# A change to a kernel

A Trainium2 kernel in raw Bass. Each change is traced through the code before it is run; then its result is given, and at the end why.

## The inputs

From the reference program:

~~~python
D_MODEL = 1024
BATCH = 1
SEQ = 256
DEPTH = 1
MEM_LEN = 256
DA_HEADS = 8
DA_HEAD_DIM = 64
DA_QK = DA_HEADS * 2 * DA_HEAD_DIM
DA_V = DA_HEADS * 2 * DA_HEAD_DIM
Q_BLOCK = 128
SSD_EXPAND = 2
SSD_INNER = SSD_EXPAND * D_MODEL
SSD_HEAD_DIM = 64
SSD_HEADS = SSD_INNER // SSD_HEAD_DIM
SSD_GROUPS = 4
SSD_HEADS_PER_GROUP = SSD_HEADS // SSD_GROUPS
SSD_STATE = 128
SSD_CONV = 4
SSD_CHUNK = 128
SSD_CONV_DIM = SSD_INNER + 2 * SSD_GROUPS * SSD_STATE
XA_HEADS = 4
XA_HEAD_DIM = D_MODEL // XA_HEADS
D_FF = 2816
N_BRANCH = 2
IN_SIZES = (DA_QK, DA_QK, DA_V, SSD_INNER, SSD_CONV_DIM, SSD_HEADS, N_BRANCH * D_MODEL)
IN_WIDTH = DA_QK + DA_QK + DA_V + SSD_INNER + SSD_CONV_DIM + SSD_HEADS + N_BRANCH * D_MODEL
NORM_EPS = 1e-6
SUBLN_EPS = 1e-5
HY_WIDTH = 512
HY_ORDER = 2
SHORT_CONV = 3
FILTER_EMB = 33
FILTER_HIDDEN = 64
DECAY_TARGET = 1e-2
FAST_DECAY = 0.3
SLOW_DECAY = 1.5
MIN_DECAY = math.log(DECAY_TARGET) / SLOW_DECAY
MLA_HEADS = 8
QK_NOPE = 64
V_DIM = 64
def setup_inputs(seed=0):
    out = dict(first_inputs(seed))
    for name, value in second_inputs(seed + 1).items():
        if name != "x":
            out[name + "_2"] = value
    return out
def setup_inputs(seed=0):
    import zlib
    import numpy as np
    out = dict(_drawn_inputs(seed))
    spreads = {}
    factors = {'ffn1_pre_g': 3.074,
     'ffn1_post_g': 4.753,
     'mix_post_g': 4.131,
     'b_gate': 8.0,
     'da_lambda_q1': 8.0,
     'da_subln_g': 6.563,
     'ssd_conv_b': 4.035,
     'ssd_norm_g': 5.479,
     'xa_pre_g': 4.973,
     'xa_post_g': 4.904,
     'mem_norm_g': 3.29,
     'ffn2_pre_g': 7.162,
     'ffn2_post_g': 8.0,
     'g_norm_2': 8.0,
     'b_gate_2': 21.402,
     'b_short_2': 8.0,
     'b_f1_2': 8.0,
     'freq_1_2': 8.0,
     'b_f2_2': 8.0,
     'freq_2_2': 8.0,
     'hy_bias_2': 5.097,
     'g_cq_2': 64.0,
     'w_uq_2': 3.772,
     'g_ckv_2': 64.0,
     'g_qn_2': 64.0,
     'g_kn_2': 64.0}
    for name, (base, spread) in spreads.items():
        noise = np.random.default_rng([zlib.crc32(name.encode()), seed]).standard_normal(out[name].shape)
        drawn = base * np.exp(spread * noise) if base else spread * noise
        out[name] = __import__('jax').numpy.asarray(drawn.astype(out[name].dtype))
    for name, factor in factors.items():
        out[name] = (out[name] * factor).astype(out[name].dtype)
    return out
~~~

## The kernel

This version passes the check below. Parts that the changes do not touch are left out, as marked.

~~~python
import math
from contextlib import ExitStack
import numpy as np
import concourse.bass as bass
from concourse import mybir
F32 = mybir.dt.float32
F32R = mybir.dt.float32r
I32 = mybir.dt.int32
ALU = mybir.AluOpType
ACT = mybir.ActivationFunctionType
AX = mybir.AxisListType
P = 128
SEQ = 256
TOK = SEQ // P
D = 1024
KD = D // P
D_FF = 2816
FF_TILES = D_FF // P
# ... lines 19 to 30 left out
HY = 512
# ... lines 32 to 37 left out
Q_LORA, KV_LORA = 384, 256
# ... lines 39 to 43 left out
BLOCK = 2048
RING = 3
STAGES = 3
TURN = 3
assert RING == STAGES == TURN
PAIRS = FF_TILES // 2
PAIR_TURNS = PAIRS - 3
W_IN_AT = {"q": 0, "k": 1024, "v": 2048, "z": 3072, "xbc": 5120, "dt": 8192, "gate": 8224}
W_IN2_AT = {"hy": 0, "z_hy": 1536, "cq": 2048, "ckv": 2432, "rope": 2688, "z_at": 2720, "gate": 3232}
def weight_blocks():
    out = []
    def add(stage, w, cols, kt=KD, row=0):
        out.append((stage, w, row, kt, cols))
    def ffn(n):
# ... lines 58 to 62 left out
    def plain(stage, w, at, n, width=256, kt=KD):
# ... lines 64 to 93 left out
    for half in range(2):
# ... lines 95 to 99 left out
def down_at(n, c):
    return FIRST[f"ffn{n}"] + (3 * c + 3 if c < PAIRS - 1 else 3 * PAIRS - 1)
def hy_at(i):
    return FIRST["hy"] + i if i < 4 else FIRST["steps"] + i - 4
# ... lines 104 to 114 stand in the diff
                    ("ssd_norm_g", 16), ("b_gate_2", 16), ("w_short_2", 36), ("b_short_2", 12), ("g_cq_2", 3),
                    ("g_ckv_2", 2)]:
    COLS[_name] = (sum(v[1] for v in COLS.values()), _len)
# ... lines 118 to 124 left out
POST_SSQ = [4, 9, 14, 18]
FIRST_PARTS, SECOND_PARTS = 2, 2
LINE = 64 / 1024
LAST_DOWN = {1: (((256, 256), False), ((256, 256), True), ((384, 128), False)),
# ... lines 129 to 135 left out
SPLIT_FROM = 1
# ... lines 137 to 145 left out
def shape_constants():
# ... lines 147 to 156 left out
    even, odd = s[0::2], s[1::2]
    low = w[0:P]
# ... lines 159 to 178 left out
def program(nc, a, out):
    with ExitStack() as ctx:
        def sb(name, shape, dt=F32, scope=ctx):
            return scope.enter_context(nc.sbuf_tensor("sb_" + name, shape, dt))
        sems = {}
        def S(name):
            if name not in sems:
                sems[name] = ctx.enter_context(nc.semaphore("s_" + name))
            return sems[name]
# ... lines 188 to 195 left out
        post_ssq = sb("post_ssq", [P, TOK, 4])
        post_sum = sb("post_sum", [P, TOK])
        ssd_ssq = sb("ssd_ssq", [P, TOK, SSD_GROUPS])
        w_raw = [sb(f"w_raw{i}", [P, BLOCK]) for i in range(RING)]
        w_hi = [sb(f"w_hi{i}", [P, BLOCK], F32R) for i in range(STAGES)]
        w_lo = [sb(f"w_lo{i}", [P, BLOCK], F32R) for i in range(STAGES)]
        x = sb("x", [P, TOK, D])
        newton = sb("newton", [P, 3, 16])
        hT_hi = sb("hT_hi", [P, KD, SEQ], F32R)
        hT_lo = sb("hT_lo", [P, KD, SEQ], F32R)
        square = sb("square", [P, 6 * P])
        ident, upper, strict, causal = square[:, 0:P], square[:, P:2 * P], square[:, 2 * P:3 * P], square[:, 3 * P:]
# ... lines 208 to 218 left out
        def place(at, name, shape, dt=F32):
            with ExitStack() as here:
                places[0] += 1
                if at:
                    sb(f"before{places[0]}", [P, int(at * 256)], F32, here)
                return sb(name, shape, dt, here)
        post_g = place(100, "post_g", [P, D])
        zeros = place(48, "zeros", [P, 512])
        ffn = {}
        for n in (1, 2):
            ffn[n] = {
                "xn": place(16, f"ffn{n}_xn", [P, TOK, D]),
                "gate": place(16, f"ffn{n}_gate", [P, 2, SEQ]),
                "act": place(18, f"ffn{n}_act", [P, 2, SEQ]),
                "hi": place(24 + LINE, f"ffn{n}_hi", [P, 2, SEQ], F32R),
# ... lines 234 to 240 stand in the diff
        mem_hi = place(82, "mem_hi", [P, KD, SEQ], F32R)
        mem_lo = place(90, "mem_lo", [P, KD, SEQ], F32R)
# ... lines 243 to 245 left out
        mem_rb = place(98, "mem_rb", [P, SEQ])
        late_hi = place(32, "late_hi", [P, KD, SEQ], F32R)
        late_lo = place(40, "late_lo", [P, KD, SEQ], F32R)
        xa_k = place(0, "xa_k", [P, KD, SEQ])
# ... lines 250 to 318 left out
        half = [[place(0, "half00", [P, 2, HY]), place(4, "half01", [P, 2, HY])],
                [place(64, "half10", [P, 2, HY]), place(100, "half11", [P, 2, HY])]]
# ... lines 321 to 330 left out
        cq = place(32, "cq", [P, TOK, Q_LORA])
# ... lines 332 to 361 left out
        banks = [ctx.enter_context(nc.psum_tensor(f"bank{i}", [P, 512], F32)) for i in range(8)]
        block_done, w_hi_in, w_lo_in = S("block_done"), S("w_hi_in"), S("w_lo_in")
        w_landed = [S(f"w_landed{i}") for i in range(RING)]
        bank_full = [S(f"bank_full{i}") for i in range(8)]
        bank_read = [S(f"bank_read{i}") for i in range(8)]
        fills = {}
        used = [0] * 8
        filled = [0] * 8
        def full(eng, key, turn=0):
            bank, _, n, b = fills[key]
            if b is None:
                eng.wait_ge(bank_full[bank], n)
            else:
                eng.wait_ge(block_done, b + 1 + TURN * turn)
            return banks[bank]
        def read(ins, key):
            ins.then_inc(bank_read[fills[key][0]], 1)
        def wait_read(eng, key, turn=0):
            eng.wait_ge(bank_read[fills[key][0]], fills[key][1] + turn)
        block = ctx.enter_context(nc.Block())
        @block.tensor
        def _(pe):
            def claim(key, bank, b=None):
                if used[bank]:
                    pe.wait_ge(bank_read[bank], used[bank])
                used[bank] += 1
                if b is None:
                    filled[bank] += 1
                fills[key] = (bank, used[bank], filled[bank], b)
                return banks[bank]
            def claim_turns(keys, bank, b, turn):
                pe.wait_ge(bank_read[bank], used[bank] + turn)
                for i, key in enumerate(keys):
                    used[bank] += 1
                    fills[key] = (bank, used[bank], filled[bank], b + TURN * i)
                return banks[bank]
            def ends(ins, key):
                ins.then_inc(bank_full[fills[key][0]], 1)
            def product(o, a_hi, a_lo, b_hi, b_lo, first, last):
                pe.matmul(o, a_hi, b_hi, start=first, stop=False)
                pe.matmul(o, a_hi, b_lo, start=False, stop=False)
                return pe.matmul(o, a_lo, b_hi, start=False, stop=last)
# ... lines 404 to 430 left out
            def feature_block(key, b, tiles, a_hi, a_lo, kt=KD, width=256, bank=None, at=0, last=True, ready=None, between=None):
                if b != SPLIT_FROM:
                    pe.wait_ge(w_lo_in, b + 1 - SPLIT_FROM)
                o = claim(key, b % 3 if bank is None else bank, b if last else None)
                mm = feature_products(o, b, tiles, a_hi, a_lo, kt, width, at, ready, between, key)
                if last:
                    mm.then_inc(block_done, 1)
                else:
                    ends(mm, key)
            def token_block(key, b, width, a_hi, a_lo, bank=None, ready=None):
                hi, lo = weights(b, KD, width)
# ... lines 442 to 464 left out
            def last_block(key, b, a_hi, a_lo, at=None):
                hi, lo = weights(b, KD, 256)
# ... lines 467 to 473 left out
                mm.then_inc(block_done, 1)
# ... lines 475 to 490 left out
            def x_added(i_post):
                def landed(t, half):
                    if t or half == 0:
                        pe.wait_ge(S("x_ready"), X_READY[i_post] - 2 + t + t * half)
                return landed
            def root_turn(n):
                pe.wait_ge(S("root"), n)
                if n == 1:
                    pe.wait_ge(S("ident_in"), 16)
                o = claim(f"rb{n}", 3)
                for t in range(TOK):
                    mm = turn(o[:, t * P:(t + 1) * P], xr[:, t:t + 1].to_broadcast([P, P]))
# ... lines 503 to 509 stand in the diff
            def mem_ready(k):
                if k % 4 == 0:
                    pe.wait_ge(S("mem_lo"), k // 4 + 1)
            def norm_turn(n, src, turns):
# ... lines 514 to 521 left out
            def norm_done(n):
                first = [group[0] for group in columns_of(n)]
                def ready(k):
                    if k in first:
                        wait_read(pe, f"norm{n}.{first.index(k)}")
                return ready
            def first_block():
# ... lines 529 to 531 left out
                for k in range(KD):
                    pe.wait_ge(S("x_odd" if k % 2 else "x_even"), k // 2 + 1)
                    if k % (KD // FIRST_PARTS) == 0:
                        part = k // (KD // FIRST_PARTS)
                        pe.wait_ge(w_landed[0] if part == FIRST_PARTS - 1 else S(f"part_landed0.{part}"), 16)
# ... lines 537 to 539 left out
                mm.then_inc(block_done, 1)
            def second_ready(k):
                if k == 0:
                    pe.wait_ge(S("x_lo"), 1)
                    pe.wait_ge(S("part_lo"), 1)
                elif k == KD // SECOND_PARTS:
                    pe.wait_ge(S("x_lo"), 2)
# ... lines 547 to 552 stand in the diff
                        if b == 0:
# ... lines 554 to 605 stand in the diff
            o, ready = claim("dt", FIRST["dt"] % 3, FIRST["dt"]), norm_done(2)
            for k in range(KD):
                ready(k)
                mm = product(o[0:SSD_HEADS, 0:SEQ], hi[:, k, :], lo[:, k, :], hT_hi[:, k, :], hT_lo[:, k, :],
                             k == 0, k == KD - 1)
            mm.then_inc(block_done, 1)
# ... lines 612 to 795 left out
            def filter_spectrum(j, bank):
                n, i = divmod(j, 4)
                if j == 0:
                    pe.wait_ge(S("folded"), 6)
                    pe.wait_ge(S("dft_f_in"), 16)
                o = claim(f"spec{n}.{i}", bank)
                src = kfil[:, i, 2 * n * HY:(2 * n + 1) * HY] if i < 2 else kdif[:, i - 2, n, :]
                ends(pe.matmul(o[:], dft_f[:, i, :], src, start=True, stop=True), f"spec{n}.{i}")
# ... lines 804 to 876 left out
            up = FIRST["ffn2"]
            for i in range(6):
                filter_taps(i, (3, 4, 5, 6, up % 3, (up + 1) % 3)[i])
            raw_turn(4, x_added(2))
# ... lines 881 to 892 stand in the diff
            token_block("cq1", FIRST["cq_rope"], P + QK_ROPE, sec_hi, sec_lo)
            for i in range(4):
                feature_block(f"zz{i}", FIRST["z_hy"] + i, 2, hT_hi, hT_lo, ready=None if i else norm_done(6))
                if i == 2:
                    pe.wait_ge(S("c_ready"), 4)
                    for k in range(5):
                        if k % 2 == 0:
                            o = claim(f"cT{k // 2}", 3 + k // 2)
                        for t in range(TOK):
                            src = cq[:, t, k * P:(k + 1) * P] if k < 3 else ckv[:, t, (k - 3) * P:(k - 2) * P]
# ... lines 903 to 907 left out
            def token_wide(key, b, kt, width, a_hi, a_lo, at):
                hi, lo = weights(b, kt, width)
# ... lines 910 to 916 left out
                mm.then_inc(block_done, 1)
# ... lines 918 to 1007 left out
            for i in range(MLA_HEADS + 2):
# ... lines 1009 to 1026 left out
                if i >= 8:
                    wide_out(f"hyo{i - 8}", FIRST["hy_out"] + i - 8, hy_hi, hy_lo, ((0, 1), (2, 6))[i - 8],
                             None if i == 9 else hy_ready,
                             between=(lambda: at_turn(3, 7)) if i == 9 else lambda: mla_turn(7))
# ... lines 1031 to 1046 left out
            for half in range(2):
                hi, lo = weights(FIRST["out"] + half, KD // 2, 512)
# ... lines 1049 to 1055 left out
                mm.then_inc(block_done, 1)
# ... lines 1057 to 1059 left out
        def _(act):
            rounded = [SPLIT_FROM]
            def round_block(b, turn=0):
# ... lines 1063 to 1069 stand in the diff
                last = part == SECOND_PARTS - 1
                act.wait_ge(w_landed[1] if last else S(f"part_landed1.{part}"), 16)
                act.activation(w_hi[1][:, c], w_raw[1][:, c], ACT.Copy).then_inc(w_hi_in if last else S("part_hi"), 1)
                rounded[0] = SPLIT_FROM + 1
# ... lines 1074 to 1079 left out
            def copy(key, dst, src):
                read(act.activation(dst, src, ACT.Copy), key)
            def two(bank):
                return bank[:].rearrange("p (t c) -> p t c", t=2)
            def norm_squares(src, junk):
                act.activation(junk[:, 0, :], src[:, 0, :], ACT.Square, accum_out=ssq[:, 0:1]).then_inc(S("norm_ssq"), 1)
# ... lines 1086 to 1091 left out
            def post_gain(i, name):
                if i:
                    act.wait_ge(S("x_ready"), X_READY[i - 1] - 1)
                act.dma_start(post_g[:], a[name].partition_broadcast(P)[:, 0, :]).then_inc(S("post_g_in"), 16)
            def ffn_part(n):
                f = ffn[n]
                def gate(j, turn=0):
                    act.wait_ge(S("ffn_pre"), FF_TILES * (n - 1) + j + 1 + 2 * turn)
                    act.activation(f["gate"][:, j % 2, :], f["gate"][:, j % 2, :], ACT.Silu).then_inc(S("ffn_gate"), 1)
                def high(j, turn=0):
                    if j >= 2:
# ... lines 1103 to 1108 stand in the diff
                copy(f"rb{n}", f["rb"][:], o[:, 0:SEQ])
                gate(0)
                high(0)
# ... lines 1112 to 1117 stand in the diff
                    act.dma_start(mem_T[:].rearrange("p k c -> p (k c)"), a["memT"]).then_inc(S("memT_in"), 16)
                gate(2)
                after(up_at(n, 2))
                high(2)
# ... lines 1122 to 1127 stand in the diff
                    act.wait_ge(S("mem_in"), 16)
                    norm_squares(mem_xn, mem_junk)
                with act.Fori(0, PAIR_TURNS) as turn:
                    b = up_at(n, 4) + STAGES
                    gate(4, turn)
                    round_block(b, turn)
                    high(4, turn)
# ... lines 1135 to 1140 stand in the diff
                    o = full(act, "mem_rb")
                    copy("mem_rb", mem_rb[:], o[:, 0:SEQ])
                    act.wait_ge(S("cols_in"), 16)
                def mem_high(side):
                    act.wait_ge(S("mem_n"), 4 * side + 4)
                    k = slice(4 * side, 4 * side + 4)
                    act.activation(mem_hi[:, k, :], mem_T[:, k, :], ACT.Copy).then_inc(S("mem_hi"), 1)
                gate(FF_TILES - 2)
                after(up_at(n, FF_TILES - 2))
                high(FF_TILES - 2)
                after(down_at(n, PAIRS - 2))
# ... lines 1152 to 1167 stand in the diff
            def out_part(stage, key, i_post):
                for i in range(3):
                    o = full(act, f"{key}{i}")
                    act.wait_ge(S("post_ssq"), POST_SSQ[i_post - 1] + i)
                    for t in range(TOK):
                        ins = act.activation(post_tmp[:, t * 256:(t + 1) * 256], o[:, t * 256:(t + 1) * 256], ACT.Square,
                                             accum_out=post_ssq[:, t, i:i + 1])
                    ins.then_inc(S("post_ssq"), 1)
                    after(FIRST[stage] + i)
                for t in range(TOK):
                    o = full(act, f"{key}3.{t}")
                    act.wait_ge(S("post_ssq"), POST_SSQ[i_post - 1] + 3 + t)
                    act.activation(post_tmp[:, t * 256:(t + 1) * 256], o[:, 0:256], ACT.Square,
                                   accum_out=post_ssq[:, t, 3:4]).then_inc(S("post_ssq"), 1)
# ... lines 1182 to 1184 left out
            act.wait_ge(S("zeros"), 1)
            act.activation(ffn[1]["gate"][:, 0, :], zeros[:, 0:SEQ], ACT.Silu)
            act.wait_ge(S("first_g_in"), 16)
            for k in range(0, KD, 2):
                act.wait_ge(S(f"xT_in{k // (KD // FIRST_PARTS)}"), 16)
                act.activation(hT[:, k, :], hT[:, k, :], ACT.Copy, scale=first_g[:, k:k + 1]).then_inc(S("x_even"), 1)
# ... lines 1191 to 1557 left out
            def mla_exps(h):
# ... lines 1559 to 1562 left out
                for q in range(2):
                    ins = act.activation(m_p[:, h % 2, q, :], o[:, q * SEQ:(q + 1) * SEQ], ACT.Exp, bias=m_st[:, 1, q:q + 1],
                                         scale=m_rs[:, q * MLA_HEADS + h:q * MLA_HEADS + h + 1],
                                         accum_out=m_sum[:, q, h:h + 1])
# ... lines 1567 to 1580 left out
            for i in range(MLA_HEADS + 2):
# ... lines 1582 to 1605 left out
                if i in (4, 6, 8, 9):
                    c = (i - 3) // 2
                    wait_read(act, f"aT{c}")
                    act.activation(at_hi[:, c, :], z_at[:, c, :], ACT.Copy).then_inc(S("at_hi"), 1)
# ... lines 1610 to 1612 left out
            for i in range(4):
# ... lines 1614 to 1616 left out
                act.activation(hT_hi[:, 2 * i:2 * i + 2, :], mg2[:, 2 * i:2 * i + 2, :], ACT.Copy).then_inc(S("fin_hi"), 1)
            after(NBLOCK - 1)
        @block.vector
        def _(dve):
            step = [0]
            def link(ins):
                step[0] += 1
                ins.then_inc(S("vector_step"), 1)
                dve.wait_ge(S("vector_step"), step[0])
            ts, tt, stt = dve.tensor_scalar, dve.tensor_tensor, dve.scalar_tensor_tensor
            def f32(t):
                return t.bitcast(F32)
# ... lines 1629 to 1635 stand in the diff
                last = part == SECOND_PARTS - 1
                dve.wait_ge(w_hi_in if last else S("part_hi"), 1)
                tt(w_lo[1][:, c], w_raw[1][:, c], f32(w_hi[1][:, c]), ALU.subtract).then_inc(w_lo_in if last else S("part_lo"), 1)
                lowered[0] = SPLIT_FROM + 1
# ... lines 1640 to 1689 left out
            def fold_decay(t, way, n=slice(0, 2)):
# ... lines 1691 to 1694 left out
                src = fold_ways(t, n)[way]
                link(tt(src, src, decay[:, FOLD[t][way], :].unsqueeze(1).to_broadcast([P, src.shape[1], HY]), ALU.mult))
            def fold_difference(t, n=slice(0, 2)):
                ahead, behind = fold_ways(t, n)
# ... lines 1699 to 1701 left out
                else:
                    link(dif)
                    ts(kdif[0:1, t], behind[0:1], -1.0, None, ALU.mult).then_inc(S("folded"), 2)
            def fold_sum(t):
                ahead, behind = fold_ways(t, slice(0, 2))
# ... lines 1707 to 1710 left out
                tt(ahead, ahead, behind, ALU.add).then_inc(S("folded"), 1)
            def spectrum_pair(n, imag):
# ... lines 1713 to 1715 left out
                e, o = half[n][imag][:, 0, :], half[n][imag][:, 1, :]
                tt(spec[:, n, at, :], e, o, ALU.add).then_inc(S("spec_on"), 1)
                tt(spec[:, n, at + 1, :], o if imag else e, e if imag else o, ALU.subtract).then_inc(S("spec_on"), 1)
# ... lines 1719 to 1724 stand in the diff
                    if j >= 2:
                        dve.wait_ge(S("ffn_lo"), done + j - 1 + 2 * turn)
# ... lines 1727 to 1732 stand in the diff
                        low_block(b, turn)
# ... lines 1734 to 1739 stand in the diff
                        low_block(b, turn)
# ... lines 1741 to 1746 stand in the diff
                    hidden_tile(0, [], [])
                    hidden_tile(1, [], [b + 1])
                    hidden_tile(2, [b + 2], [b + 3])
                    hidden_tile(3, [], [b + 4])
# ... lines 1751 to 1764 left out
                if n == 1:
                    def mem_normal(first, last):
                        for k in range(first, last):
                            stt(mem_T[:, k, :], mem_T[:, k, :], col("mem_norm_g", k), mem_rb[:], ALU.mult, ALU.mult)\
                                .then_inc(S("mem_n"), 1)
                    def mem_low(side):
                        dve.wait_ge(S("mem_hi"), side + 1)
                        k = slice(4 * side, 4 * side + 4)
# ... lines 1773 to 1781 stand in the diff
                    hidden_tile(FF_TILES - 1, [], [b + 2], 0, [mem_lows])
                else:
                    first, second = slice(0, 1), slice(1, 2)
                    fold_decay(1, 0, first)
                    def next_decay():
                        fold_decay(1, 1, first)
                        fold_decay(1, 0, second)
                    def last_decay():
                        fold_decay(1, 1, second)
# ... lines 1791 to 1809 stand in the diff
            def residual(i_post, keys, y, last):
                inverse_root(rstd[:, 2:4], post_ssq[:, :, last], 2, D, EPS, post_sum[:])
                for key in keys:
                    wait_read(dve, key)
                for t, c in ((0, slice(0, D)), (1, slice(0, D // 2)), (1, slice(D // 2, D))):
                    stt(x[:, t, c], y[:, t, c], rstd[:, 2 + t:3 + t], x[:, t, c], ALU.mult, ALU.add).then_inc(S("x_ready"), 1)
                dve.wait_ge(S("x_ready"), X_READY[i_post])
            def out_part(stage, key, i_post):
                dve.wait_ge(S("post_g_in"), 16 * (i_post + 1))
                for i in range(3):
                    dve.wait_ge(S("post_ssq"), POST_SSQ[i_post - 1] + i + 1)
# ... lines 1821 to 1828 left out
                for t in range(TOK):
                    dve.wait_ge(S("post_ssq"), POST_SSQ[i_post - 1] + 4 + t)
# ... lines 1831 to 2383 left out
        def _(sp):
# ... lines 2385 to 2402 left out
            with sp.Fori(2, NBLOCK // RING) as turn:
                for i in range(RING):
                    sp.wait_ge(w_lo_in, (turn - 1) * RING + i + 1 - SPLIT_FROM)
                    sp.dma_start(w_raw[i][:], a["w"][bass.ds(turn * RING + i, 1)].rearrange("b p c -> p (b c)"))\
                        .then_inc(w_landed[i], 16)
# ... lines 2408 to 2418 left out
def kernel(**inputs):
# ... lines 2420 to 2425 left out
    stream = np.zeros((NBLOCK, P, BLOCK), np.float32)
    for n, (_, w, first, kt, columns) in enumerate(BLOCKS):
        rows = given[w][0][first:first + kt * P].reshape(kt, P, -1).transpose(1, 0, 2)
        width = sum(c for _, c in columns)
        part = stream[n, :, 0:kt * width].reshape(P, kt, width)
        at = 0
# ... lines 2432 to 2437 stand in the diff
        return v.reshape(v.shape[0], -1, P).transpose(2, 1, 0).reshape(P, -1)
    arrays["cols"] = np.concatenate([over_partitions(given[n][0]) for n in COLS], axis=1)
    arrays["rows"] = np.concatenate([given[n][0].reshape(1, -1) for n in ROWS], axis=1)
    fcols = np.stack([given[n][0] for n in ("b_f1_2", "freq_1_2", "b_f2_2", "freq_2_2")], axis=1)
# ... lines 2442 to 2457 left out
~~~

## The check

Each version is built for the chip and then run in the instruction-level simulator with its race detector on. The run must end, and the outputs must be finite and agree with the reference within bounds. A version can fail by a data race, a semaphore race, a deadlock, NaN or inf, wrong values, a read of memory that it has not written, or a refusal by the build. The simulator fills memory that was never written with NaN and refuses most reads of bytes that still belong to an earlier tile. The race detector takes semaphore waits and drains, with what follows from them, as order. Queue order serves between TensorE's matmuls and transposes, except in the row-tile case below; on another engine it does not order a compute instruction's write after an earlier compute instruction's read, whatever the distance. It also counts as data races, when nothing orders them, two engines on one PSUM bank and 32-partition quadrant, reads included; two matmuls from different row tiles of one tiling mode into one bank and quadrant; and two Pool instructions in which different Q7 cores both read or both write the same 16 partitions, the cores being counted from each operand's start partition. A wait on an engine's compute instruction covers its earlier compute instructions. Most reads of SBUF or PSUM bytes last written under another tensor's name are refused, padding included.

## Change 1, to the kernel above

~~~diff
--- before.py
+++ after.py
@@ -104,11 +104,13 @@
 def gate_at(i):
     return FIRST["gate2"] + i if i < 2 else FIRST["steps"] + i
 BLOCKS = weight_blocks()
+MIXED_PAIRS = PAIRS - 1
 NBLOCK = len(BLOCKS)
 assert NBLOCK % RING == 0
 FIRST = {}
 for _n, _b in enumerate(BLOCKS):
     FIRST.setdefault(_b[0], _n)
+MIXED_OF = {down_at(n, c): MIXED_PAIRS * (n - 1) + c for n in (1, 2) for c in range(MIXED_PAIRS)}
 COLS = {}
 for _name, _len in [("ffn1_pre_g", 8), ("mix_pre_g", 8), ("xa_pre_g", 8), ("mem_norm_g", 8), ("ffn2_pre_g", 8),
                     ("g_norm_2", 8), ("b_gate", 16), ("da_subln_g", 1), ("ssd_conv_w", 96), ("ssd_conv_b", 24),
@@ -234,7 +236,15 @@
                 "lo": place(26 + LINE, f"ffn{n}_lo", [P, 2, SEQ], F32R),
                 "junk": place(28 + LINE, f"ffn{n}_junk", [P, 512]),
                 "rb": place(31, f"ffn{n}_rb", [P, SEQ]),
+                "joined": place(40, f"ffn{n}_joined", [P, TOK, 512]),
+                "parts": place(44, f"ffn{n}_parts", [P, 3, 256]),
             }
+        mix_raw = place(40 + LINE, "mix_raw", [P, 768])
+        mix_hi = place(43 + LINE, "mix_hi", [P, 768], F32R)
+        mix_lo = place(46 + LINE, "mix_lo", [P, 768], F32R)
+        sum_raw = place(49 + LINE, "sum_raw", [P, 4, P])
+        sum_hi = place(51 + LINE, "sum_hi", [P, 4, P], F32R)
+        sum_lo = place(53 + LINE, "sum_lo", [P, 4, P], F32R)
         hT = place(32, "hT", [P, KD, SEQ])
         mem_xn = place(72, "mem_xn", [P, TOK, D])
         mem_junk = place(68, "mem_junk", [P, 1, D])
@@ -503,7 +513,7 @@
                 ends(mm, f"rb{n}")
             def mem_root_turn():
                 pe.wait_ge(S("mem_root"), 1)
-                o = claim("mem_rb", 7)
+                o = claim("mem_rb", (FIRST["ffn1"] + 1) % 3)
                 for t in range(TOK):
                     mm = turn(o[:, t * P:(t + 1) * P], mem_r[:, t:t + 1].to_broadcast([P, P]))
                 ends(mm, "mem_rb")
@@ -547,6 +557,9 @@
                     pe.wait_ge(w_lo_in, 1)
             def ffn_part(n, norm):
                 f = ffn[n]
+                last_bank = (FIRST[f"ffn{n}"] + 2) % 3
+                def up_bank(j):
+                    return (FIRST[f"ffn{n}"] + j % 2) % 3
                 def up_block(j, turn=None, between=None):
                     b = up_at(n, j)
                     if turn is None:
@@ -554,52 +567,97 @@
                             first_block()
                             return
                         ready = second_ready if b == SPLIT_FROM else None if j else norm_done(norm)
-                        feature_block(f"up{n}.{j}", b, 2, hT_hi, hT_lo, ready=ready, between=between)
+                        feature_block(f"up{n}.{j}", b, 2, hT_hi, hT_lo, bank=up_bank(j), ready=ready, between=between)
                         return
                     pe.wait_ge(w_lo_in, b + 1 - SPLIT_FROM + TURN * turn)
-                    o = claim_turns([f"up{n}.{j + 2 * i}" for i in range(PAIR_TURNS)], b % 3, b, turn)
+                    o = claim_turns([f"up{n}.{j + 2 * i}" for i in range(PAIR_TURNS)], up_bank(j), b, turn)
                     feature_products(o, b, 2, hT_hi, hT_lo, key=f"up{n}.{j}").then_inc(block_done, 1)
-                def down_block(c, turn=0, parts=(512,), all_three=False):
+                def mixed_block(c, turn=0, parts=(512,), all_three=False):
                     b = down_at(n, c)
+                    first, last = c == 0, c == MIXED_PAIRS - 1
                     pe.wait_ge(w_lo_in, b + 1 - SPLIT_FROM + TURN * turn)
+                    hi, lo = w_hi[b % STAGES], w_lo[b % STAGES]
+                    top, low = slice(0, P), slice(P, SEQ)
+                    b11, u2, b22, b21 = (slice(i * 256, (i + 1) * 256) for i in range(4))
+                    u1, u3, u4 = (slice(i * 256, (i + 1) * 256) for i in range(3))
+                    def tile_in(k):
+                        pe.wait_ge(S("ffn_lo"), FF_TILES * (n - 1) + 2 * c + 1 + k + 2 * turn)
+                    def plain_half(o, k, t):
+                        h = slice(1024 + k * 512, 1536 + k * 512)
+                        return product(o[:], f["hi"][:, k, t], f["lo"][:, k, t], hi[:, h], lo[:, h], first and k == 0, False)
+                    def of_tile(q, half, k, t, m_hi, m_lo, m, begins):
+                        return product(banks[3 + q][:, half * 256:(half + 1) * 256], f["hi"][:, k, t], f["lo"][:, k, t],
+                                       m_hi[:, m], m_lo[:, m], first and begins, last)
+                    def of_sum(q, half, i, m_hi, m_lo, m, begins):
+                        return product(banks[3 + q][:, half * 256:(half + 1) * 256], sum_hi[:, i, :], sum_lo[:, i, :],
+                                       m_hi[:, m], m_lo[:, m], first and begins, last)
+                    def open_bank(q):
+                        if first:
+                            claim(f"mixed{n}.{q}", 3 + q, down_at(n, MIXED_PAIRS - 1))
+                    if first:
+                        claim(f"down{n}.1", 7)
+                    tile_in(0)
+                    plain_half(banks[7], 0, top)
+                    open_bank(0)
+                    of_tile(0, 0, 0, top, hi, lo, b11, True)
+                    tile_in(1)
+                    plain_half(banks[7], 1, top)
+                    of_tile(0, 1, 1, top, hi, lo, b21, False)
+                    open_bank(1)
+                    of_tile(1, 1, 1, low, mix_hi, mix_lo, u4, True)
+                    pe.wait_ge(S("ffn_sum_lo"), MIXED_PAIRS * (n - 1) + c + 1 + turn)
+                    of_sum(1, 0, 3, hi, lo, b22, False)
+                    open_bank(2)
+                    of_sum(2, 0, 0, mix_hi, mix_lo, u1, True)
+                    of_sum(2, 1, 1, hi, lo, u2, False)
+                    open_bank(3)
+                    of_sum(3, 0, 2, mix_hi, mix_lo, u3, True)
+                    if first:
+                        claim(f"down{n}.3", last_bank, down_at(n, PAIRS - 1))
+                    plain_half(banks[last_bank], 0, low)
+                    for m, (a, w) in enumerate(((f["hi"], hi), (f["hi"], lo), (f["lo"], hi))):
+                        at = 0
+                        for width in parts if all_three or m == 2 else (512,):
+                            mm = pe.matmul(banks[last_bank][:, at:at + width], a[:, 1, low], w[:, 1536 + at:1536 + at + width],
+                                           start=False, stop=False)
+                            at += width
+                    mm.then_inc(block_done, 1)
+                def last_down():
+                    b = down_at(n, PAIRS - 1)
+                    pe.wait_ge(w_lo_in, b + 1 - SPLIT_FROM)
                     hi, lo = halves(b, 2, D)
+                    at = {0: up_bank(0), 1: 7, 2: up_bank(1), 3: last_bank}
                     for k in range(2):
-                        pe.wait_ge(S("ffn_lo"), FF_TILES * (n - 1) + 2 * c + 1 + k + 2 * turn)
-                        for i in range(4):
+                        pe.wait_ge(S("ffn_lo"), FF_TILES * (n - 1) + 2 * (PAIRS - 1) + 1 + k)
+                        for i in (0, 2, 1, 3) if k else (1, 3, 0, 2):
                             t, h = slice(i // 2 * P, (i // 2 + 1) * P), slice(i % 2 * 512, (i % 2 + 1) * 512)
-                            first, last = c == 0 and k == 0, c == PAIRS - 1 and k == 1
-                            if k == 0 or i < 3 or len(parts) == 1:
-                                mm = product(o[i][:], f["hi"][:, k, t], f["lo"][:, k, t], hi[:, k, h], lo[:, k, h], first, last)
-                            else:
-                                for m, (a, w) in enumerate(((f["hi"], hi), (f["hi"], lo), (f["lo"], hi))):
-                                    at = 0
-                                    for width in parts if all_three or m == 2 else (512,):
-                                        cut = slice(i % 2 * 512 + at, i % 2 * 512 + at + width)
-                                        mm = pe.matmul(o[i][:, at:at + width], a[:, k, t], w[:, k, cut], start=False, stop=False)
-                                        at += width
-                            if c == PAIRS - 1 and k == 1 and i < 3:
+                            if k == 0 and i % 2 == 0:
+                                claim(f"down{n}.{i}", at[i])
+                            mm = product(banks[at[i]][:], f["hi"][:, k, t], f["lo"][:, k, t], hi[:, k, h], lo[:, k, h],
+                                         k == 0 and i % 2 == 0, k == 1)
+                            if k == 1 and i < 3:
                                 ends(mm, f"down{n}.{i}")
                     mm.then_inc(block_done, 1)
                 for j in range(3):
                     up_block(j, between=(lambda: root_turn(n)) if j == 3 - n else None)
-                o = [claim(f"down{n}.{i}", 3 + i, down_at(n, PAIRS - 1) if i == 3 else None) for i in range(4)]
-                down_block(0, 0, *LAST_DOWN[n][0])
+                mixed_block(0, 0, *LAST_DOWN[n][0])
                 up_block(3)
                 with pe.Fori(0, PAIR_TURNS) as turn:
                     up_block(4, turn)
-                    down_block(1, turn, *LAST_DOWN[n][1])
+                    mixed_block(1, turn, *LAST_DOWN[n][1])
                     up_block(5, turn)
+                up_block(FF_TILES - 2)
                 if n == 1:
                     mem_root_turn()
-                up_block(FF_TILES - 2)
-                down_block(PAIRS - 2, 0, *LAST_DOWN[n][2])
+                mixed_block(PAIRS - 2, 0, *LAST_DOWN[n][2])
                 up_block(FF_TILES - 1)
-                down_block(PAIRS - 1)
+                last_down()
             pe.wait_ge(S("zeros"), 1)
             stay_warm(zeros[:, 0:P], zeros[:], 1)
             ffn_part(1, 0)
             for i in range(4):
-                feature_block(f"kv{i}", FIRST["xa_k"] + i, 2, mem_hi, mem_lo, ready=None if i else mem_ready)
+                feature_block(f"kv{i}", FIRST["xa_k"] + i, 2, mem_hi, mem_lo, bank=(6, 5, 1, 0)[i],
+                              ready=None if i else mem_ready)
                 if i == 2:
                     norm_turn(2, mix_xn, 1)
             hi, lo = weights(FIRST["dt"], KD, SSD_HEADS)
@@ -881,12 +939,11 @@
             for i in (6, 7):
                 filter_taps(i, (up + 2) % 3 if i == 6 else (up + 1) % 3)
             ffn_part(2, 4)
-            at = (0, 1, 2, 7, (FIRST["cq"] + 1) % 3, (FIRST["cq"] + 2) % 3)
             for i in range(6):
-                filter_spectrum(i, at[i])
+                filter_spectrum(i, 3 + i % 4)
             raw_turn(5, x_added(3))
             for i in (6, 7):
-                filter_spectrum(i, at[i - 2])
+                filter_spectrum(i, (FIRST["cq"] + i - 5) % 3)
             token_block("cq0", FIRST["cq"], 256, sec_hi, sec_lo, ready=norm_done(5))
             token_block("ckv", FIRST["ckv"], 256, sec_hi, sec_lo)
             norm_turn(6, sec_xn, 2)
@@ -1063,7 +1120,12 @@
                 act.wait_ge(w_landed[b % RING], 16 * (b // RING + 1 + turn))
                 if b >= STAGES:
                     act.wait_ge(block_done, b - STAGES + 1 + TURN * turn)
-                act.activation(w_hi[b % STAGES][:], w_raw[b % RING][:], ACT.Copy).then_inc(w_hi_in, 1)
+                if b in MIXED_OF:
+                    act.wait_ge(S("ffn_mixed"), MIXED_OF[b] + 1 + turn)
+                    act.activation(w_hi[b % STAGES][:], w_raw[b % RING][:], ACT.Copy)
+                    act.activation(mix_hi[:], mix_raw[:], ACT.Copy).then_inc(w_hi_in, 1)
+                else:
+                    act.activation(w_hi[b % STAGES][:], w_raw[b % RING][:], ACT.Copy).then_inc(w_hi_in, 1)
             def round_second(part):
                 n = BLOCK // SECOND_PARTS
                 c = slice(part * n, (part + 1) * n)
@@ -1103,6 +1165,14 @@
                         act.wait_ge(block_done, down_at(n, j // 2 - 1) + 1 + TURN * turn)
                     wait_read(act, f"up{n}.{j}", turn)
                     act.activation(f["hi"][:, j % 2, :], f["act"][:, j % 2, :], ACT.Copy).then_inc(S("ffn_hi"), 1)
+                def sums_high(c, turn=0):
+                    act.wait_ge(S("ffn_sum"), MIXED_PAIRS * (n - 1) + c + 1 + turn)
+                    act.activation(sum_hi[:], sum_raw[:], ACT.Copy).then_inc(S("ffn_sum_hi"), 1)
+                def part_copies():
+                    for i, (q, half) in enumerate(((0, 0), (2, 0), (3, 0))):
+                        o = full(act, f"mixed{n}.{q}")
+                        ins = act.activation(f["parts"][:, i, :], o[:, 0:256], ACT.Copy)
+                        ins.then_inc(S("ffn_parts"), 1)
                 if n == 1:
                     after(up_at(n, 0))
                 o = full(act, f"rb{n}")
@@ -1112,6 +1182,7 @@
                 after(up_at(n, 0))
                 gate(1)
                 high(1)
+                sums_high(0)
                 after(up_at(n, 1))
                 if n == 1:
                     act.dma_start(mem_xn[:], a["mem"].rearrange("(t p) d -> p t d", p=P)).then_inc(S("mem_in"), 16)
@@ -1122,6 +1193,7 @@
                 after(down_at(n, 0))
                 gate(3)
                 high(3)
+                sums_high(1)
                 after(up_at(n, 3))
                 if n == 1:
                     post_gain(0, POST[0])
@@ -1135,6 +1207,7 @@
                     round_block(b + 1, turn)
                     gate(5, turn)
                     high(5, turn)
+                    sums_high(2, turn)
                     round_block(b + 2, turn)
                 rounded[0] += TURN * PAIR_TURNS
                 if n == 1:
@@ -1152,16 +1225,16 @@
                 if n == 1:
                     mem_high(0)
                     mem_high(1)
+                part_copies()
                 gate(FF_TILES - 1)
                 high(FF_TILES - 1)
                 after(up_at(n, FF_TILES - 1))
-                for i in range(4):
-                    o = full(act, f"down{n}.{i}")
-                    if i % 2:
-                        wait_read(act, f"down{n}.{i}")
-                    if i:
-                        act.wait_ge(S("post_ssq"), (0 if n == 1 else POST_SSQ[2]) + i)
-                    act.activation(f["junk"][:], o[:], ACT.Square, accum_out=post_ssq[:, i // 2, i % 2:i % 2 + 1])\
+                for m, i in enumerate((0, 2, 1, 3)):
+                    wait_read(act, f"down{n}.{i}")
+                    src = banks[fills[f"down{n}.{i}"][0]][:] if i % 2 else f["joined"][:, i // 2, :]
+                    if m:
+                        act.wait_ge(S("post_ssq"), (0 if n == 1 else POST_SSQ[2]) + m)
+                    act.activation(f["junk"][:], src, ACT.Square, accum_out=post_ssq[:, i // 2, i % 2:i % 2 + 1])\
                        .then_inc(S("post_ssq"), 1)
                 if n == 1:
                     after(down_at(n, PAIRS - 1))
@@ -1629,7 +1702,19 @@
             lowered = [SPLIT_FROM]
             def low_block(b, turn=0):
                 dve.wait_ge(w_hi_in, b + 1 - SPLIT_FROM + TURN * turn)
-                tt(w_lo[b % STAGES][:], w_raw[b % RING][:], f32(w_hi[b % STAGES][:]), ALU.subtract).then_inc(w_lo_in, 1)
+                ins = tt(w_lo[b % STAGES][:], w_raw[b % RING][:], f32(w_hi[b % STAGES][:]), ALU.subtract)
+                if b in MIXED_OF:
+                    ins = tt(mix_lo[:], mix_raw[:], f32(mix_hi[:]), ALU.subtract)
+                ins.then_inc(w_lo_in, 1)
+            def mix_block(b, turn=0):
+                w = w_raw[b % RING]
+                dve.wait_ge(w_landed[b % RING], 16 * (b // RING + 1 + turn))
+                p = MIXED_OF[b]
+                tt(mix_raw[:, 0:512], w[:, 0:512], w[:, 256:768], ALU.add).then_inc(S("ffn_mixing"), 1)
+                dve.wait_ge(S("ffn_mixing"), 2 * p + 1 + 2 * turn)
+                tt(w[:, 256:512], mix_raw[:, 0:256], w[:, 512:768], ALU.add).then_inc(S("ffn_mixing"), 1)
+                dve.wait_ge(S("ffn_mixing"), 2 * p + 2 + 2 * turn)
+                tt(mix_raw[:, 512:768], w[:, 256:512], w[:, 768:1024], ALU.add).then_inc(S("ffn_mixed"), 1)
             def low_second(part):
                 n = BLOCK // SECOND_PARTS
                 c = slice(part * n, (part + 1) * n)
@@ -1719,6 +1804,36 @@
             def ffn_part(n):
                 f = ffn[n]
                 done = FF_TILES * (n - 1)
+                def first_sum(c, turn):
+                    p = MIXED_PAIRS * (n - 1) + c
+                    even = f["act"][:, 0, :]
+                    if p:
+                        dve.wait_ge(S("ffn_sum_hi"), p + turn)
+                    tt(sum_raw[:, 2, :], even[:, 0:P], even[:, P:SEQ], ALU.subtract).then_inc(S("ffn_summing"), 1)
+                def other_sums(c, turn):
+                    p = MIXED_PAIRS * (n - 1) + c
+                    even, odd = f["act"][:, 0, :], f["act"][:, 1, :]
+                    dve.wait_ge(S("ffn_summing"), 2 * p + 1 + 2 * turn)
+                    tt(sum_raw[:, 1, :], sum_raw[:, 2, :], odd[:, P:SEQ], ALU.add)
+                    tt(sum_raw[:, 0, :], even[:, P:SEQ], odd[:, P:SEQ], ALU.subtract).then_inc(S("ffn_summing"), 1)
+                    dve.wait_ge(S("ffn_summing"), 2 * p + 2 + 2 * turn)
+                    tt(sum_raw[:, 3, :], sum_raw[:, 1, :], odd[:, 0:P], ALU.subtract).then_inc(S("ffn_sum"), 1)
+                def sums_low(c, turn):
+                    p = MIXED_PAIRS * (n - 1) + c
+                    dve.wait_ge(S("ffn_sum_hi"), p + 1 + turn)
+                    tt(sum_lo[:], sum_raw[:], f32(sum_hi[:]), ALU.subtract).then_inc(S("ffn_sum_lo"), 1)
+                def join():
+                    dve.wait_ge(S("ffn_parts"), 3 * n)
+                    y, (p1, p5, p7) = f["joined"], (f["parts"][:, i, :] for i in range(3))
+                    o = [banks[fills[f"mixed{n}.{q}"][0]] for q in range(4)]
+                    read(tt(y[:, 0, 0:256], o[0][:, 256:512], p1, ALU.add), f"mixed{n}.0")
+                    read(tt(p1, o[2][:, 256:512], p1, ALU.subtract), f"mixed{n}.2")
+                    wait_read(dve, f"mixed{n}.2")
+                    link(tt(p5, p5, p1, ALU.add))
+                    tt(y[:, 0, 256:512], p5, o[1][:, 0:256], ALU.subtract)
+                    read(tt(y[:, 1, 256:512], p5, p7, ALU.subtract), f"mixed{n}.3")
+                    link(tt(p7, p7, p1, ALU.subtract))
+                    read(tt(y[:, 1, 0:256], o[1][:, 256:512], p7, ALU.add), f"mixed{n}.1")
                 def hidden_tile(j, between, behind, turn=0, ahead_of=()):
                     steps = list(ahead_of)
                     o = full(dve, f"up{n}.{j}", turn)
@@ -1727,6 +1842,14 @@
                     tt(f["gate"][:, j % 2, :], o[:, 0:SEQ], f["rb"][:], ALU.mult).then_inc(S("ffn_pre"), 1)
                     dve.wait_ge(S("ffn_gate"), done + j + 1 + 2 * turn)
                     read(tt(f["act"][:, j % 2, :], o[:, SEQ:2 * SEQ], f["gate"][:, j % 2, :], ALU.mult), f"up{n}.{j}")
+                    mixed = j < 2 * MIXED_PAIRS
+                    if mixed:
+                        wait_read(dve, f"up{n}.{j}", turn)
+                        if j % 2:
+                            other_sums(j // 2, turn)
+                    for b in behind:
+                        if b in MIXED_OF:
+                            mix_block(b, turn)
                     for b in between:
                         if steps:
                             steps.pop(0)()
@@ -1734,6 +1857,8 @@
                     dve.wait_ge(S("ffn_hi"), done + j + 1 + 2 * turn)
                     tt(f["lo"][:, j % 2, :], f["act"][:, j % 2, :], f32(f["hi"][:, j % 2, :]), ALU.subtract)\
                         .then_inc(S("ffn_lo"), 1)
+                    if mixed:
+                        (sums_low if j % 2 else first_sum)(j // 2, turn)
                     for b in behind:
                         if steps:
                             steps.pop(0)()
@@ -1741,6 +1866,7 @@
                 b = lowered[0]
                 assert b == up_at(n, 0) + STAGES
                 if n == 1:
+                    mix_block(b)
                     low_block(b)
                 wait_read(dve, f"rb{n}")
                 if n == 1:
@@ -1773,9 +1899,11 @@
                         tt(mem_lo[:, k, :], mem_T[:, k, :], f32(mem_hi[:, k, :]), ALU.subtract).then_inc(S("mem_lo"), 1)
                     dve.wait_ge(S("memT_in"), 16)
                     dve.wait_ge(S("cols_in"), 16)
-                    wait_read(dve, "mem_rb")
-                    mem_normal(0, 2)
-                    hidden_tile(FF_TILES - 2, [b], [b + 1], 0, [lambda: mem_normal(2, 5), lambda: mem_normal(5, 8)])
+                    def mem_first():
+                        wait_read(dve, "mem_rb")
+                        mem_normal(0, 4)
+                    hidden_tile(FF_TILES - 2, [b], [b + 1], 0, [mem_first, lambda: mem_normal(4, 8)])
+                    join()
                     def mem_lows():
                         mem_low(0)
                         mem_low(1)
@@ -1791,19 +1919,31 @@
                         fold_difference(1, first)
                     hidden_tile(FF_TILES - 2, [b], [b + 1], 0, [next_decay, last_decay])
                     fold_difference(1, second)
+                    join()
                     hidden_tile(FF_TILES - 1, [], [])
                     dve.wait_ge(S("folded"), 5)
                     fold_sum(1)
                 lowered[0] += 3 if n == 1 else 2
                 i_post = 0 if n == 1 else 3
                 dve.wait_ge(S("post_g_in"), 16 * (i_post + 1))
-                for i in (1, 0, 3, 2):
+                y = f["joined"]
+                def gained(i, src):
                     t, h = i // 2, slice(i % 2 * 512, (i % 2 + 1) * 512)
+                    return stt(f["xn"][:, t, h], src, 0.5, post_g[:, h], ALU.mult, ALU.mult)
+                for i in (0, 2):
                     key = f"down{n}.{i}"
                     o = full(dve, key)
-                    if i % 2 == 0:
-                        dve.wait_ge(S("post_ssq"), POST_SSQ[i_post] - 3 + i)
-                    read(stt(f["xn"][:, t, h], o[:], 0.5, post_g[:, h], ALU.mult, ALU.mult), key)
+                    if i == 0:
+                        wait_read(dve, f"mixed{n}.1")
+                    read(tt(y[:, i // 2, :], o[:], y[:, i // 2, :], ALU.add), key)
+                for i in (1, 3):
+                    key = f"down{n}.{i}"
+                    read(gained(i, full(dve, key)[:]), key)
+                    wait_read(dve, f"down{n}.{i - 1}")
+                    scaled = gained(i - 1, y[:, (i - 1) // 2, :])
+                    if i == 3:
+                        link(scaled)
+                dve.wait_ge(S("post_ssq"), POST_SSQ[i_post] - 2)
                 link(stt(post_sum[:], post_ssq[:, :, 0], 1.0 / D, post_eps[:], ALU.mult, ALU.add))
                 dve.wait_ge(S("post_ssq"), POST_SSQ[i_post])
                 residual(i_post, [f"down{n}.{i}" for i in range(4)], f["xn"], 1)
@@ -2432,6 +2572,9 @@
         for c, m in columns:
             part[:, :, at:at + m] = rows[:, :, c:c + m]
             at += m
+    for n in MIXED_OF:
+        top, low = stream[n, :, 0:1024].copy(), stream[n, :, 1024:2048].copy()
+        stream[n] = np.concatenate([top[:, 0:512], low[:, 256:512], low[:, 0:256], top[:, 512:], low[:, 512:]], axis=1)
     arrays["w"] = stream
     def over_partitions(v):
         v = v.reshape(-1, v.shape[-1])
~~~

### Trace

1. The diff, in order.
- Tables: `MIXED_PAIRS` = 10. `MIXED_OF` numbers down blocks 0..9 for ffn1 and 10..19 for ffn2.
- SBUF: new `joined`, `parts`, `mix_*` and `sum_*` at 40 to 55 KiB of the overlay.
- `mem_root_turn` moves from bank 7 to bank `(FIRST["ffn1"] + 1) % 3`.
- PE `ffn_part`: `up_bank(j)` replaces `b % 3`. `mixed_block` uses banks 3..6, 7 and `last_bank`. `last_down` is new.
- `kv` banks become 6, 5, 1, 0, and the spectrum banks change.
- ACT: `round_block` waits `ffn_mixed` and writes `mix_hi`. `sums_high` and `part_copies` are added, and the squares are reordered.
- DVE: `mix_block`, the sums and `join` are added. `low_block` also writes `mix_lo`. The final gains now follow the adds of `down{n}.0` and `down{n}.2` into `joined`.
- Host: mixed blocks are laid out as b11, b12, b22, b21, top half, low half.

2. Is the algebra right? `mix_block` gives u1 = B11+B12, u3 = B12+B22, u2 = B11+B12+B22 (in `w[:, 256:512]`) and u4 = u2+B21. The sums are s2 = A11-A21, s1 = s2+A22, s0 = A21-A22 and s3 = s1-A12. In `join`, y[0] low is A12·B21 + A11·B11. Then p1 = s1·u2 - A11·B11, and p5 = s0·u1 + p1 = A11·B12 + s1·B22. Subtracting s3·B22 leaves A11·B12 + A12·B22. Subtracting s2·u3 leaves A21·B12 + A22·B22. The last term, A22·u4 + s2·u3 - p1, is A21·B11 + A22·B21. All four quarters are right.

3. Do the start flags lose a half bank? In q0 only half 0 begins; in q1 half 1 begins and half 0 follows; in q2 half 0 begins. The PSUM page of the Trainium skill says that a first matmul clears the bits of the whole bank, and that a later one without the flag overwrites where the bit is clear. Each second half therefore overwrites once and accumulates afterwards. The start flags lose no half bank.

4. Mixing counts. For p = 0, `ffn_mixing` waits are 1 then 2 and `ffn_mixed` reaches 1. For block F+9, p = 2 at turn 0 waits 5 and 6; at turn 7 it waits 19 and 20, and `ffn_mixed` reaches 10. ACT waits `MIXED_OF[b] + 1 + turn`, which is 3 at turn 0 and 10 at turn 7. These agree.

5. Can DVE overwrite `mix_raw` while its previous `low_block` still reads it? The added `wait_read(dve, f"up{n}.{j}", turn)` waits on a later DVE instruction than that read, so it covers the read. ACT's read is covered by `w_hi_in`. `mix_hi` and `mix_lo` are rewritten only after `block_done` of b-3, the previous down block. Closed.

6. Sums: `first_sum` waits `ffn_sum_hi` >= p + turn. `other_sums` waits 2p+1 and 2p+2. `sums_high(c)` follows `high(2c+1)`, whose wait is `block_done` of down c-1, so PE is off `sum_hi`. PE waits `ffn_sum_lo` >= 10(n-1)+c+1+turn. Closed.

7. Overlay: `joined` (40..44) and `parts` (44..47) lie over `mix_raw`, `mix_hi` and `mix_lo`. `part_copies` starts after `block_done` of the last mixed block, and `join` waits `ffn_parts` 3n, so PE, ACT and DVE have finished with the mix buffers. `zeros` (48..50) lies under `mix_lo` and `sum_raw`. Its printed readers precede block 0's end on PE, or precede ACT's rounding of block 3. Closed for the printed uses.

8. Up banks, first trips, n = 1, F = 0. Formerly `up1.0`, `up1.1` and `up1.2` had bank b % 3, that is 0, 1, 2. `up_bank` now gives `(0 + j % 2) % 3`, that is 0, 1, 0. Does `up1.2` claim bank 0 while `up1.0` is unread, and can that read happen? `feature_block` runs `o = claim(key, ...)` before `feature_products(..., between, key)`. `claim` does `if used[bank]: pe.wait_ge(bank_read[bank], used[bank])`. `first_block`'s claim is in left-out lines. Banks 1 and 2 are ruled out for it: in the passing code `up1.1` or `up1.2` claimed those before the root turn, and would have waited on its read. Bank 3 is ruled out because `root_turn` claims that. Block 0's rule `b % 3` gives bank 0. Then `used[0]` >= 1 and PE waits for `up1.0` to be read.

9. Who reads `up1.0`? Only DVE's `hidden_tile(0)`, through `read(tt(f["act"]...), f"up{n}.{j}")`. Before it DVE executes `wait_read(dve, f"rb{n}")`, and the tile multiplies by `f["rb"]`. `bank_read[3]` for `rb1` is raised by ACT's `copy(f"rb{n}", f["rb"][:], ...)`, after `full(act, "rb1")`. That needs `ends(mm, f"rb{n}")` from PE's `root_turn(1)`.

10. Where does PE issue `root_turn(1)`? The line is `up_block(j, between=(lambda: root_turn(n)) if j == 3 - n else None)`. For n = 1 this is j = 2, so the root turn is inside the products of `up1.2`, behind its claim. The chain is: PE's claim of bank 0 for `up1.2` waits for the read of `up1.0`; DVE waits for `rb1` to be copied; ACT waits for `rb1` to be full; PE cannot reach `root_turn(1)`. The cycle is closed. No other printed increment of `bank_read[0]` stands in for the missing one.

11. Does n = 2 do the same? There 3 - n = 1, so the root turn runs inside `up2.1` in bank (F+1)%3, before `up2.2` claims up0's bank. DVE can read `up2.0`. The cycle belongs to n = 1 alone.

12. Later places. `mem_rb` in bank 1 follows the read of `up1.19`, and ACT copies it before `gate(20)`. No cycle there. `mixed` banks get one read each in `join`, matching one claim each. `down1.0` and `down1.2` take the up banks after tiles 20 and 21 are read. These hold.

13. Weighing: arithmetic, mixing and overlay close under their waits. The reuse of bank 0 by the third up tile, ahead of the root turn that lets the first be consumed, stops the kernel in the first three blocks on every schedule. The one reservation is the unprinted bank of `first_block`. The forecast is a deadlock.

Verdict before the run: it deadlocks (chance of passing: 8 in 100).

### Result

The version deadlocked.

~~~text
DeadlockException: Deadlock detected!
simulate(): machine quiescent with 46 timeline(s) still parked — deadlock:
  core 0 I-11253: parked on SemWait { wait: SyncWait { sync_type: semaphore, id: 96, ant_name: Some("barrier_Pool_Activation_PE_DVE_SP_gather"), wait_mode: sem_ge_imm, wait_value: Some(4), wait_reg: None }, receive_overhead_ns: 8 }
  core 0 I-11274: parked on SemWait { wait: SyncWait { sync_type: semaphore, id: 102, ant_name: Some("s_w_lo_in"), wait_mode: sem_ge_reg, wait_value: None, wait_reg: Some("SP_tmp_11207") }, receive_overhead_ns: 0 }
  core 0 I-135: parked on SemWait { wait: SyncWait { sync_type: semaphore, id: 114, ant_name: Some("s_bank_read0"), wait_mode: sem_ge_imm, wait_value: Some(1), wait_reg: None }, receive_overhead_ns: 29 }
~~~

## Why change 1 failed

Another version passed the same check. Against the failing version (the hunks that bear on the fault; 5 others are left out):

~~~diff
--- before.py
+++ after.py
@@ -555,11 +556,13 @@
                 elif k == KD // SECOND_PARTS:
                     pe.wait_ge(S("x_lo"), 2)
                     pe.wait_ge(w_lo_in, 1)
+            def open_mixed(n, q):
+                claim(f"mixed{n}.{q}", 3 + q, down_at(n, MIXED_PAIRS - 1))
             def ffn_part(n, norm):
                 f = ffn[n]
                 last_bank = (FIRST[f"ffn{n}"] + 2) % 3
                 def up_bank(j):
-                    return (FIRST[f"ffn{n}"] + j % 2) % 3
+                    return last_bank if n == 1 and j == 2 else (FIRST[f"ffn{n}"] + j % 2) % 3
                 def up_block(j, turn=None, between=None):
                     b = up_at(n, j)
                     if turn is None:
~~~

PE stops at the claim of `up1.2`. The changed `up_block` passes `bank=up_bank(j)`, and `up_bank` returns `(FIRST[f"ffn{n}"] + j % 2) % 3`, so tiles 0 and 2 of the first FFN share bank 0. `claim` then runs `pe.wait_ge(bank_read[bank], used[bank])`, which is the reported wait: `s_bank_read0`, value 1, at I-135. Only DVE's tile 0 can raise it, and DVE first executes `wait_read(dve, f"rb{n}")`. ACT raises that count when it copies `rb1`, which `root_turn(1)` must fill. For n = 1 the `between` callback of `up1.2` issues that turn, after the claim. PE, ACT and DVE therefore wait in a ring.

In the passing kernel `b % 3` gave `up1.2` a bank of its own, so the root turn could be issued.

The repair's `return last_bank if n == 1 and j == 2 else ...` restores bank 2 for that tile. This breaks the ring and is a cure. The other printed addition, `open_mixed`, only wraps the claims of banks 3 to 6 and does not touch this wait.

The rule is in the code: a wait whose increment depends on a later instruction of the same queue. A chip would hang too (not run): the Trainium skill's page on debugging hangs lists an unsatisfiable set of semaphore waits among the causes.

The trace in hindsight. Steps 8 to 10 decided it: the claim of bank 0 for `up1.2`, the read of `up1.0` behind `rb1`, and `root_turn(1)` behind the claim. The recount holds: `used[0]` is 1, ten mixed pairs per FFN, waits 5 and 6 at turn 0 and 19 and 20 at turn 7, and the seven-product algebra closes.



Step 8 rested partly on a left-out line, the claim in `first_block`, and took bank 0 from the rule `b % 3`. The message's `s_bank_read0` with value 1 settles that doubt. PE stops before any `mixed_block`, so the result says little about steps 2 to 7, 11 and 12.

To carry over. When a change gives PSUM tiles fewer banks, follow each new reuse to its reader, and check that nothing this reader needs is issued on TensorE after the claim that waits for it, work placed in a callback inside the block included.
